# A change to a kernel

A Trainium2 kernel in Tile. Each change is traced through the code before it is run; then its result is given, and at the end why.

## The inputs

From the reference program:

~~~python
D_MODEL = 1024
BATCH = 1
SEQ = 2048
DEPTH = 1
HEAD_DIM = 64
M_HEADS = 4
M_WIDTH = M_HEADS * HEAD_DIM
M_CONV = 4
M_CHUNK = 64
M_NORM_EPS = 1e-6
R_HEADS = 4
R_WIDTH = R_HEADS * HEAD_DIM
R_DECAY_LORA = 32
R_AAA_LORA = 32
R_GATE_LORA = 64
R_LN_EPS = 64e-5
A_HEADS = 4
A_QK_DIM = HEAD_DIM
A_V_DIM = 2 * HEAD_DIM
A_WIDTH = A_HEADS * A_V_DIM
A_BLOCK = 128
A_NORM_EPS = 1e-5
MIX_WIDTH = M_WIDTH + R_WIDTH + A_WIDTH
D_FF = 4 * D_MODEL
NORM_EPS = 1e-6
M_SEGS = (M_WIDTH, M_WIDTH, M_WIDTH, M_WIDTH, M_HEADS, M_HEADS)
R_SEGS = (R_WIDTH, R_WIDTH, R_WIDTH, R_DECAY_LORA, R_AAA_LORA, R_GATE_LORA)
A_SEGS = (A_HEADS * 2 * A_QK_DIM, A_HEADS * 2 * A_QK_DIM, A_WIDTH)
M_PROJ = sum(M_SEGS)
R_PROJ = sum(R_SEGS)
A_PROJ = sum(A_SEGS)
IN_PROJ = M_PROJ + R_PROJ + A_PROJ
kernel_name = 'hybrid_mlstm_rwkv7_diffattn'
_first_inputs = setup_inputs
_narrow_inputs = setup_inputs
~~~

The reference program's inputs, by name, type and shape:

~~~text
x: float32 [1, 2048, 1024]
norm1_g: float32 [1, 1024]
w_in: float32 [1, 1024, 3464]
m_conv_w: float32 [1, 4, 512]
m_conv_b: float32 [1, 512]
m_b_i: float32 [1, 4]
m_b_f: float32 [1, 4]
m_norm_g: float32 [1, 256]
r_mu: float32 [1, 896]
r_w0: float32 [1, 256]
r_w_up: float32 [1, 32, 256]
r_a0: float32 [1, 256]
r_a_up: float32 [1, 32, 256]
r_g_up: float32 [1, 64, 256]
r_k_k: float32 [1, 256]
r_k_a: float32 [1, 256]
r_r_k: float32 [1, 4, 64]
r_ln_g: float32 [1, 256]
r_ln_b: float32 [1, 256]
a_lq1: float32 [1, 64]
a_lk1: float32 [1, 64]
a_lq2: float32 [1, 64]
a_lk2: float32 [1, 64]
a_norm_g: float32 [1, 512]
w_out: float32 [1, 1024, 1024]
norm2_g: float32 [1, 1024]
w_ff_up: float32 [1, 1024, 4096]
w_ff_down: float32 [1, 4096, 1024]
final_g: float32 [1024]
~~~

## The kernel

This version passes the check below. Parts that the changes do not touch are left out, as marked.

~~~python
import math
from contextlib import ExitStack
import numpy as np
import concourse.bass as bass
import concourse.tile as tile
from concourse import mybir
from concourse.masks import make_identity
from concourse._compat import with_exitstack
F32 = mybir.dt.float32
F32R = mybir.dt.float32r
BF16 = mybir.dt.bfloat16
I32 = mybir.dt.int32
# ... lines 13 to 17 left out
P = 128
S = 2048
D = 1024
FF = 4096
KT = 8
T = 512
# ... lines 24 to 26 left out
NPC = 2 * NC
# ... lines 28 to 34 left out
def load(nc, i, out, in_):
    (nc.sync if i % 2 == 0 else nc.scalar).dma_start(out, in_)
class Env:
    pass
# ... lines 39 to 45 left out
def consts(ctx, tc, e, vf, vg, lw, hb, tb, lq, cm):
    e.cp = ctx.enter_context(tc.tile_pool(name="const", bufs=1))
    e.vf = e.cp.tile([P, NV], F32, name="vf")
    with tc.high_priority():
        tc.nc.sync.dma_start(e.vf, vf)
    with tc.tile_pool(name="tmp0", bufs=1) as tp, Lane(tc, 90000):
        consts_(ctx, tc, e, tp, vg, lw, hb, tb, lq, cm)
def consts_(ctx, tc, e, tp, vg, lw, hb, tb, lq, cm):
    nc = tc.nc
    cp = e.cp
    def ct(name, shape, dt=F32):
        return cp.tile(shape, dt, name=name)
# ... lines 58 to 83 left out
    lqt = tp.tile([P, 4, 64], F32, name="lqt")
    nc.scalar.dma_start(lqt, lq.partition_broadcast(P))
    lt = tp.tile([P, 2, 64], F32, name="lamt")
    ls = tp.tile([P, 2], F32, name="lams")
# ... lines 88 to 91 left out
    nc.vector.tensor_tensor(e.nlam, ls[:, 1:2], ls[:, 0:1], ALU.subtract)
# ... lines 93 to 99 left out
    mkf = tp.tile([P, P], F32, name="amkf")
# ... lines 101 to 105 left out
def rsqrt(nc, e, y, x, t):
    nc.gpsimd.tensor_tensor(y, x, e.nhalf[:, 0:x.shape[-1]], ALU.pow)
# ... lines 108 to 110 left out
def bcast_rows(nc, e, dg, ps, col):
    n = col.shape[1]
    d3 = dg.rearrange("p (a b) -> p a b", a=n)
    nc.vector.tensor_tensor(d3, e.ident.unsqueeze(1).to_broadcast([P, n, P]), col.unsqueeze(2).to_broadcast([P, n, P]), ALU.mult)
    nc.tensor.matmul(ps, e.ones, dg, start=True, stop=True)
def norm(tc, e, sp, raw, pp, ptag, src, gofs, emit, w=T, order=range(KT)):
    nc = tc.nc
    n = w // P
    acc = sp.tile([P, T], F32, name="nacc", tag="nacc", bufs=1)[:, :w]
    for k in range(KT):
        if k == 0:
            nc.scalar.activation(acc, src[k], AF.Square)
        else:
            sq = raw()[:, :w]
            nc.scalar.activation(sq, src[k], AF.Square)
            nc.vector.tensor_tensor(acc, acc, sq, ALU.add)
    ps = pp.tile([P, T], F32, name="nps", tag=ptag)
    for tt in range(n):
        nc.tensor.matmul(ps[:, tt:tt + 1], acc[:, tt * P:(tt + 1) * P], e.ones[:, 0:1], start=True, stop=True)
# ... lines 130 to 132 left out
    ps = pp.tile([P, T], F32, name="nps", tag=ptag)[:, :w]
    bcast_rows(nc, e, raw()[:, :w], ps, sm[:, 1])
    nc.scalar.copy(acc, ps)
    for k in order:
        emit(k, src[k], e.vf[:, gofs + k:gofs + k + 1], acc)
def split(nc, hi, lo, src, lo_eng):
    nc.scalar.activation(hi, src, AF.Copy)
    lo_eng.tensor_tensor(lo, src, hi.bitcast(F32), ALU.subtract)
def mm3(nc, out, pairs):
    n = len(pairs)
    for i, (sh, sl, mh, ml) in enumerate(pairs):
# ... lines 144 to 146 left out
class Weights:
    def __init__(s, tc, e, wp, bufs=6, width=512):
        s.tc, s.e, s.wp, s.bufs, s.width = tc, e, wp, bufs, width
    def get(s, src, cols, kt=KT):
        tc, nc = s.tc, s.tc.nc
        w = kt * cols // 4
        kq = kt // 4
        parts = []
        with tc.high_priority():
            for q in range(4):
                raw = s.wp.tile([P, s.width], F32, name="wraw", tag="wraw", bufs=3)
                hi = s.wp.tile([P, s.width], F32R, name="whi", tag="whi", bufs=s.bufs)
                lo = s.wp.tile([P, s.width], F32R, name="wlo", tag="wlo", bufs=s.bufs)
                s.e.dq += 1
                if kq:
                    load(nc, s.e.dq, raw[:, 0:w].rearrange("p (k c) -> p k c", k=kq), src[:, q * kq:(q + 1) * kq, :])
                else:
                    load(nc, s.e.dq, raw[:, 0:w], src[:, q // 2, q % 2 * w:(q % 2 + 1) * w])
                split(nc, hi[:, 0:w], lo[:, 0:w], raw[:, 0:w], nc.gpsimd)
                parts.append((hi, lo))
        def f(k, c0, c1):
            q, o = (k // kq, k % kq * cols) if kq else (2 * k + c0 // w, -(c0 // w) * w)
            return tuple(t[:, o + c0:o + c1] for t in parts[q])
        return f
class Proj:
    def __init__(s, ctx, tc, e, xt, pools):
        s.tc, s.e, s.xt = tc, e, xt
        s.hhi, s.hlo, s.rst, s.rcol = {}, {}, {}, {}
        s.last = e.cp.tile([P, 5], F32, name="last")
        tc.nc.gpsimd.memset(s.last, 0.0)
# ... lines 177 to 180 left out
        s.hp = ctx.enter_context(tc.tile_pool(name="hp", bufs=1))
        s.w = Weights(tc, e, ctx.enter_context(tc.tile_pool(name="wp1", bufs=2)), 5, 528)
        s.xp = ctx.enter_context(tc.tile_pool(name="xp", bufs=2))
        s.pd = ctx.enter_context(tc.tile_pool(name="pd", bufs=2, space=PSUM))
        d, a, m, i, c, l = (s.pd, "pd"), *[(pools[k], k) for k in ("pa", "pm", "pi", "pc", "pl")]
        s.pn, s.more = (l, i), ((d, d, m, m), (a, c, d, d))
    def raw(s, half, c, k):
        x = s.xp.tile([P, T], F32, name="xk", tag="xk", bufs=3)
        load(s.tc.nc, k, x, s.xt[half * 2 + c, k])
        return x
    def first(s, wi, wg):
        with s.tc.using_default_side("right"), s.tc.tile_pool(name="x0", bufs=1) as x0:
            with s.tc.high_priority():
                xs = [[x0.tile([P, T], F32, name=f"x0_{c}{k}") for k in range(KT)] for c in range(2)]
                for c in range(2):
                    for k in range(KT):
                        s.tc.nc.sync.dma_start(xs[c][k], s.xt[c, k])
                for c in range(2):
                    s.scaled(0, c, lambda k: xs[c][k], lambda: x0.tile([P, T], F32, name="sq", tag="sq", bufs=8))
            s.evp = (x0, 8)
            with Lane(s.tc, 1000000):
                s.cols_r(wi, wg, range(2))
            s.evp = (s.ep, 3)
    def ev(s, name="ev", dt=F32, w=T):
        pool, bufs = s.evp
        return pool.tile([P, w], dt, name=name, tag="ev", bufs=bufs)
    def features(s, half, c, known):
        s.half, s.known = half, known
        hi = s.hp.tile([P, KT, T], F32R, name="hhi", tag=f"hhi{c}")
        lo = s.hp.tile([P, KT, T], F32R, name="hlo", tag=f"hlo{c}")
        s.hhi[c], s.hlo[c] = hi, lo
        s.rst[c] = s.xp.tile([P, T], F32, name="nrst", tag=f"nrst{c}", bufs=1)
        return hi, lo, s.rst[c]
    def scaled(s, half, c, src, sq):
        tc, e = s.tc, s.e
        nc = tc.nc
        hi, lo, acc = s.features(half, c, False)
        for k in range(KT):
            x, g = src(k), e.vf[:, V_N1 + k:V_N1 + k + 1]
            nc.scalar.activation(hi[:, k], x, AF.Copy, scale=g)
            nc.vector.scalar_tensor_tensor(lo[:, k], x, g, hi[:, k].bitcast(F32), ALU.mult, ALU.subtract)
        s.keep(half, c)
        s.rcol[c] = s.stats(half, c, src, acc, sq)
    def stats(s, half, c, src, acc, sq=None):
        tc, e = s.tc, s.e
        nc = tc.nc
        for k in range(KT):
            x = src(k)
            if k == 0:
                nc.scalar.activation(acc, x, AF.Square)
            else:
                y = sq() if sq else x
                nc.scalar.activation(y, x, AF.Square)
                nc.vector.tensor_tensor(acc, acc, y, ALU.add)
        pool, tag = s.pn[c if sq else 0]
        with Lane(tc, -10000) if sq else ExitStack():
            ps = pool.tile([P, T], F32, name="nps", tag=tag)
            for tt in range(4):
                nc.tensor.matmul(ps[:, tt:tt + 1], acc[:, tt * P:(tt + 1) * P], e.ones[:, 0:1], start=True, stop=True)
# ... lines 240 to 244 left out
            nc.scalar.copy(acc, ps)
            nc.sync.dma_start(e.rstd[half][c], acc[0:1])
        return sm[:, 1]
    def second(s):
        for c in range(2):
            acc = s.xp.tile([P, T], F32, name="nrs2", tag="nrs2", bufs=1)
            s.stats(1, c, lambda k: s.raw(1, c, k), acc)
# ... lines 252 to 254 left out
    def again(s, half, known):
        nc = s.tc.nc
        with s.tc.high_priority():
            for c in range(2):
                hi, lo, rst = s.features(half, c, known)
                if not known:
                    nc.sync.dma_start(rst, s.e.rstd[half][c].partition_broadcast(P))
                for q in range(4):
                    for t, d in ((hi, 0), (lo, 1)):
                        load(nc, q, t[:, 2 * q:2 * q + 2].bitcast(F32), s.e.feat[half][c][d][:, 2 * q:2 * q + 2])
    def start(s, half):
        nc = s.tc.nc
        with s.tc.high_priority():
            for c in range(2):
                hi, lo, rst = s.features(half, c, True)
                nc.sync.dma_start(rst, s.e.rstd[half][c].partition_broadcast(P))
                for k in range(KT):
                    x = s.raw(half, c, k)
                    nc.vector.scalar_tensor_tensor(x, x, s.e.vf[:, V_N1 + k:V_N1 + k + 1], rst, ALU.mult, ALU.mult)
                    split(nc, hi[:, k], lo[:, k], x, nc.vector if k % 2 else nc.gpsimd)
                s.keep(half, c)
    def feat(s, src, cols, out, pools=None):
        nc = s.tc.nc
        w = s.w.get(src, cols)
        for c in range(2):
            for j in range(0, cols, P):
                m = min(P, cols - j)
                pool, tag = (s.pd, "pd") if pools is None else pools[2 * c + j // P]
                ps = pool.tile([P, T], F32, name="pd", tag=tag)
                mm3(nc, ps[:m], [(*w(k, j, j + m), s.hhi[c][:, k], s.hlo[c][:, k]) for k in range(KT)])
                with s.tc.high_priority():
                    out(j // P, c, ps[:m])
    def token(s, src, dst, gates=None):
        nc = s.tc.nc
        m = 256 if gates is None else 264
        w = s.w.get(src, m)
        for tt in range(8):
# ... lines 292 to 294 left out
            with s.tc.high_priority():
# ... lines 296 to 298 left out
                if gates is not None:
# ... lines 300 to 306 left out
    def hilo(s, dsthi, dstlo):
        nc = s.tc.nc
        def f(j, c, ps):
# ... lines 310 to 316 left out
            nc.vector.tensor_tensor(l_, ps, h_.bitcast(F32), ALU.subtract)
# ... lines 318 to 320 left out
    def shift(s, i, c, ps, dst):
# ... lines 322 to 325 left out
        nc.gpsimd.tensor_copy(t[:, 0:1], s.last[:, i:i + 1])
# ... lines 327 to 331 left out
        nc.gpsimd.tensor_copy(s.last[:, i:i + 1], t[:, T:T + 1])
# ... lines 333 to 348 left out
    def cols_r(s, wi, wg, units):
# ... lines 350 to 353 left out
        for u in units:
            if u < 2:
                s.feat(wi[u], 256, out(u), None if half else s.more[u])
            elif u == 2:
# ... lines 358 to 386 left out
class Rwkv:
    def __init__(s, tc, e, rp, pa, pm, pi, pc):
        s.tc, s.e, s.rp, s.pp = tc, e, rp, dict(pa=pa, pm=pm, pi=pi, pc=pc)
        nc = tc.nc
        G = nc.gpsimd
# ... lines 392 to 408 left out
        for i in range(3):
            xe, xo = t(f"XE{i}", [P, 2, NC, 192]), t(f"XO{i}", [P, 2, NC, 192])
            for h2, x_ in enumerate((xe, xo)):
                b = HS[h2]
                G.tensor_copy(x_[b].rearrange("p a c x -> p (a c) x")[:, :, 128:192], e.ident[b, b].unsqueeze(1).to_broadcast([64, 2 * NC, 64]))
            s.X.append((xe, xo))
        s.n = 0
    def tl(s, name, shape, bufs=1, tag=None):
        return s.rp.tile(shape, F32, name=name, tag=tag or name, bufs=bufs)
    def ps(s, w=512, name="pm"):
        return s.pp[name].tile([P, 512], F32, name=name, tag=name)[:, 0:w]
    def prepare(s, g):
        tc, e, tl, ps = s.tc, s.e, s.tl, s.ps
        nc = tc.nc
        V, A, G, PE = nc.vector, nc.scalar, nc.gpsimd, nc.tensor
# ... lines 424 to 430 left out
        A.activation(lt[0:32], pm_[0:32, 4], AF.Tanh)
        V.tensor_copy(lt[32:64], pm_[32:64, 4])
        A.activation(lt[64:128], pm_[64:128, 4], AF.Tanh, scale=0.5)
        V.tensor_scalar(lt[64:128], lt[64:128], 0.5, 0.5, ALU.mult, ALU.add)
        sig, a = tl("rsig", [P, 2, n]), tl("ra", [P, 2, n], 2)
        for i, dst in enumerate((sig, a)):
# ... lines 437 to 440 left out
            for t in range(2):
                A.activation(dst[:, t], q[:, t * n:(t + 1) * n], AF.Tanh, bias=e.hw[:, 2 * i + t:2 * i + t + 1], scale=0.5)
# ... lines 443 to 446 left out
        for t in range(2):
            A.activation(sq[:, t], k_[:, t], AF.Square, scale=vf[:, V_KK + t:V_KK + t + 1])
# ... lines 449 to 467 left out
        A.activation(E1[:, :, :, 1:65], cum.rearrange("p a (c t) -> p a c t", c=NC), AF.Exp, scale=-EXPMH)
        A.activation(cum, cum, AF.Exp, scale=EXPMH)
        return dict(o=o, p=pm_, lt=lt, a=a, nkk=nkk, E0=cum, E1=E1)
    def scores(s, x):
        tc, e, tl, ps = s.tc, s.e, s.tl, s.ps
        nc = tc.nc
        V, A, G, PE = nc.vector, nc.scalar, nc.gpsimd, nc.tensor
# ... lines 475 to 482 left out
        for h2 in range(2):
            for w, (dst, of) in enumerate(((vr, 1), (vv, 0))):
                for t in range(2):
                    load(nc, w, dst[HS[1 - h2], t], e.rv[of + o:of + o + n, t * P + h2 * 64:t * P + h2 * 64 + 64].rearrange("(c s) i -> s c i", c=NC))
        G.tensor_tensor(vv, vv, vr, ALU.subtract)
# ... lines 488 to 495 left out
        A.copy(gt, q.rearrange("p (c t i) -> p t c i", c=NC, t=2))
# ... lines 497 to 505 left out
        t1 = nkk
        V.scalar_tensor_tensor(t1, nkk, -1.0, a, ALU.mult, ALU.mult)
        V.tensor_tensor(BK[HS[0], :, :, lo_], c4(t1)[HS[0]], E0c[HS[0]], ALU.mult)
        V.tensor_tensor(BK[HS[1], :, :, hi_], c4(t1)[HS[1]], E0c[HS[1]], ALU.mult)
# ... lines 510 to 522 left out
        for t in range(2):
# ... lines 524 to 527 left out
            for h2, X, TK, mk in ((0, XE, TE, s.mE), (1, XO, TO, s.mO)):
# ... lines 529 to 533 left out
                A.copy(TK[:, t], q[:, :, 128:192])
# ... lines 535 to 548 left out
    def invert(s, x):
        tc, e, tl, ps = s.tc, s.e, s.tl, s.ps
        nc = tc.nc
        V, A, G, PE = nc.vector, nc.scalar, nc.gpsimd, nc.tensor
# ... lines 553 to 574 left out
        for w, (src, dr, dst) in enumerate(((v16, vd, Vbd), (T16, td, Tbd))):
            load(nc, w, s.diag(dr), src)
            for h2 in range(2):
                load(nc, w, dst[HS[h2]], dr[h2, :, 0:4096].rearrange("c (s x) -> s c x", s=64))
# ... lines 579 to 597 left out
    def chain(s, x):
        tc, e, tl, ps = s.tc, s.e, s.tl, s.ps
        nc = tc.nc
        V, A, G, PE = nc.vector, nc.scalar, nc.gpsimd, nc.tensor
# ... lines 602 to 604 left out
        A.copy(GE[HS[1]], vv[HS[1]])
        V.tensor_copy(GO[HS[0]], vv[HS[0]])
        A.copy(UE[HS[1]], vv[HS[1]])
# ... lines 608 to 610 left out
        t2 = lambda x: x.rearrange("p (a b) -> p a b", a=2)
        V.tensor_copy(GE[HS[0], :, 0], ST[HS[0]])
        A.copy(GO[HS[1], :, 0], ST[HS[1]])
        for ch in range(NC):
# ... lines 615 to 623 left out
            V.tensor_copy(Z, t2(z))
# ... lines 625 to 627 left out
            V.tensor_copy(UE[HS[0], :, ch], t2(u[HS[0]]))
            A.copy(UO[HS[1], :, ch], t2(u[HS[1]]))
# ... lines 630 to 636 left out
            V.tensor_tensor(sn, t2(w), ST, ALU.add)
# ... lines 638 to 642 left out
            A.copy(Y[:, :, ch], t2(y))
        Yf = Y.rearrange("p a c b -> p (a c) b")
        st = tl("rst", [P, 4, NPC], 2)
        V.tensor_reduce(st[:, 0], Yf, AX.X, ALU.add)
        V.tensor_scalar(st[:, 0], st[:, 0], -1.0 / 64, None, ALU.mult)
        bc = lambda x: x.unsqueeze(2).to_broadcast([P, NPC, 64])
        V.tensor_tensor(Yf, Yf, bc(st[:, 0]), ALU.add)
        ysq = tl("rysq", [P, NPC, 64], tag="ryT")
        A.activation(ysq, Yf, AF.Square)
        V.tensor_reduce(st[:, 1], ysq, AX.X, ALU.add)
        V.tensor_scalar(st[:, 1], st[:, 1], 1.0 / 64, 64e-5, ALU.mult, ALU.add)
        rsqrt(nc, e, st[:, 2], st[:, 1], st[:, 3])
        V.tensor_tensor(Yf, Yf, bc(st[:, 2]), ALU.mult)
# ... lines 656 to 662 left out
    def post(s, x):
        tc, e, tl, ps = s.tc, s.e, s.tl, s.ps
# ... lines 665 to 672 left out
        for t in range(2):
            nc.scalar.copy(yT[:, :, t].rearrange("p h (c t) -> p c h t", c=NC),
# ... lines 675 to 677 left out
class Mlstm:
    def __init__(s, tc, e, mp, pm, p2):
        s.tc, s.e, s.mp, s.pm, s.p2 = tc, e, mp, pm, p2
    def tl(s, name, shape, bufs=1, tag=None):
        return s.mp.tile(shape, F32, name=name, tag=tag or name, bufs=bufs)
    def ps(s, w=512):
        return s.pm.tile([P, 512], F32, name="pl", tag="pl")[:, 0:w]
    def gates(s, half):
        tc, e = s.tc, s.e
        nc = tc.nc
        V, A, G, PE = nc.vector, nc.scalar, nc.gpsimd, nc.tensor
        t_ = lambda n, tag=None: s.tl(n, [32, P], tag=tag)
        gi, gf, z, z2, acc = t_("gi", "mdx"), t_("gf", "mo"), t_("gz", "mh"), t_("gz2", "mkw"), t_("gacc", "mva")
        q = s.ps(256)
        for i, g in enumerate((gi, gf)):
# ... lines 693 to 695 left out
        A.activation(z, z, AF.Exp)
# ... lines 697 to 700 left out
        V.tensor_scalar(acc, z2, 1.0 / 17, None, ALU.mult)
        for k in range(7, 0, -1):
            V.scalar_tensor_tensor(acc, acc, 1.0 / (2 * k + 1), z2, ALU.add, ALU.mult)
        V.scalar_tensor_tensor(acc, acc, 1.0, z, ALU.add, ALU.mult)
        V.tensor_scalar(acc, acc, -2.0, None, ALU.mult)
        V.scalar_tensor_tensor(gf, gf, 0.0, acc, ALU.min, ALU.add)
# ... lines 707 to 709 left out
        V.tensor_tensor(u, gi, b, ALU.subtract)
# ... lines 711 to 734 left out
        A.activation(rows[:, 1], s.Mt, AF.Exp, bias=mc[:, 0:1], scale=-1.0)
        V.tensor_tensor(rows[:, 2], b, s.Mt, ALU.add)
        A.activation(rows[:, 2], rows[:, 2], AF.Exp, scale=-1.0)
        A.activation(rows[:, 3], u, AF.Exp, bias=mc[:, 1:2])
        A.activation(mc[:, 2:3], mc[:, 0:1], AF.Exp, bias=mc[:, 1:2])
# ... lines 740 to 747 left out
    def run(s, half, ch):
        tc, e = s.tc, s.e
        nc = tc.nc
        V, A, G, PE = nc.vector, nc.scalar, nc.gpsimd, nc.tensor
        tl, ps = s.tl, s.ps
# ... lines 753 to 756 left out
        bc = lambda x, m: x.unsqueeze(2).to_broadcast([P, x.shape[1], m])
# ... lines 758 to 765 left out
        A.activation(ob, ob, AF.Tanh, scale=0.5)
# ... lines 767 to 772 left out
        G.affine_select(dx, dx, [[0, 4], [1, P]], ALU.is_ge, NEG, base=0, channel_multiplier=-1)
        A.activation(dx, dx, AF.Exp)
# ... lines 775 to 808 left out
        A.activation(sq, hm, AF.Square)
# ... lines 810 to 820 left out
        A.copy(yT.rearrange("p a n -> p (a n)"), q)
        nc.sync.dma_start(e.mixT[oo // T][0:256, oo % T:oo % T + n].rearrange("(t p) n -> p t n", p=P), yT)
class Attention:
    def __init__(s, ctx, tc, e):
        s.tc, s.e = tc, e
        s.kp = ctx.enter_context(tc.tile_pool(name="akv", bufs=1))
        s.sp = ctx.enter_context(tc.tile_pool(name="asb", bufs=2))
# ... lines 828 to 833 left out
    def run(s, ck):
        e, kp, sp, pS, pT, pO = s.e, s.kp, s.sp, s.pS, s.pT, s.pO
        nc = s.tc.nc
        V, A, G, PE = nc.vector, nc.scalar, nc.gpsimd, nc.tensor
# ... lines 838 to 840 left out
        for h in range(4):
            Kst, Q = [], []
            for c in range(2):
# ... lines 844 to 848 left out
                Kst.append(k)
                qq = []
                for w, src in enumerate((e.aqh, e.aql)):
                    t = kp.tile([P, T], F32R, name="Qd", tag=f"Qd{c}{w}")
                    nc.sync.dma_start(t[0:64].bitcast(F32), src[qhf][h][r, qo:qo + T])
                    nc.sync.dma_start(t[64:128].bitcast(F32), src[qhf][h][r, qo:qo + T])
                    qq.append(t)
                Q.append(qq)
# ... lines 857 to 862 left out
            for ii in range(4):
# ... lines 864 to 867 left out
                ks = list(range(0, n, T)) + [n]
# ... lines 869 to 871 left out
                for c in range(2):
                    E = sp.tile([P, S], F32, name="E", tag=f"E{c}", bufs=2 - c)
                    mb = sp.tile([P, 4], F32, name="mb", tag="mb")
                    for j in range(nb):
# ... lines 876 to 878 left out
                        last = j == nb - 1
                        PE.matmul(s_[:, :k1 - k0], Q[c][0][:, qs], Kst[c][:, k0:k1], start=True, stop=False)
                        PE.matmul(s_[:, :k1 - k0], Q[c][1][:, qs], Kst[c][:, k0:k1], start=False, stop=not last)
                        if last:
# ... lines 883 to 890 left out
                    A.activation(E[:, :n], E[:, :n], AF.Exp, bias=nm, accum_out=l)
                    Es.append(E)
                    ls.append(l)
# ... lines 894 to 899 left out
                for j in range((n + T - 1) // T):
# ... lines 901 to 905 left out
                    A.copy(pt[:, :w], t_[:, :w])
# ... lines 907 to 911 left out
                A.activation(sq, osb[:, ii], AF.Square, accum_out=ss[:, ii:ii + 1])
# ... lines 913 to 922 left out
            A.copy(ot, t_)
            nc.sync.dma_start(e.mixT[ck][512 + h * P:512 + (h + 1) * P], ot)
class Tail:
    def __init__(s, ctx, tc, e, xt, wo, wu, wd, out):
        s.tc, s.e, s.xt, s.wo, s.wu, s.wd, s.out = tc, e, xt, wo, wu, wd, out
# ... lines 928 to 932 left out
        s.hp = p(s.hctx, "th", bufs=10)
        s.ap = p(s.actx, "ta", bufs=2)
        s.pd = p(ctx, "pdt", bufs=2, space=PSUM)
        s.py = p(ctx, "pyt", bufs=2, space=PSUM)
    def slot(s, g, dt=F32):
        return (s.xp if g < 4 else s.xp2).tile([P, T], dt, name="x", tag=f"x{g}", bufs=4)
    def hl(s, pool=None):
        pool = pool or s.hp
        return (pool.tile([P, T], F32R, name="hh", tag="hh"), pool.tile([P, T], F32R, name="hl", tag="hl"))
    def raw(s):
        return s.np.tile([P, T], F32, name="traw", tag="traw", bufs=3)
    def load(s, c, pool=None):
        nc = s.tc.nc
        m = []
        for k in range(KT):
            r = s.raw()
            load(nc, k, r, s.e.mixT[c][k * P:(k + 1) * P])
            t = s.hl(pool)
            split(nc, t[0], t[1], r, nc.vector)
            m.append(t)
        return m
    def outproj(s, c, m, x2, g, pd=None, keep=None):
        nc = s.tc.nc
        for u in range(4):
            w = s.w.get(s.wo[u], 256)
            for j in range(2):
                d = 2 * u + j
                xr = s.raw()
                load(nc, d, xr, s.xt[c, d])
                ps = (pd or s.pd).tile([P, T], F32, name="pd", tag="pd")
                mm3(nc, ps, [(*w(k, j * P, (j + 1) * P), m[k][0], m[k][1]) for k in range(KT)])
                t = s.slot(g[d // 4])
                with s.tc.high_priority():
                    nc.vector.tensor_tensor(t, ps, xr, ALU.add)
                    if keep:
                        nc.sync.dma_start(keep[d], t)
                x2.append(t)
            yield u
    def hidden(s, x2):
        nc = s.tc.nc
        h2 = []
        def emit(k, src, g, rst):
            r = s.raw()
            nc.vector.scalar_tensor_tensor(r, src, g, rst, ALU.mult, ALU.mult)
            t = s.hl()
            split(nc, t[0], t[1], r, nc.vector if k % 2 else nc.gpsimd)
            h2.append(t)
        with s.tc.high_priority():
            norm(s.tc, s.e, s.np, s.raw, s.pd, "pd", x2, V_N2, emit)
        return h2
    def ffn(s, x2, h2):
# ... lines 984 to 986 left out
        def up(fb):
            w = s.w.get(s.wu[fb], 256)
            ah = s.ap.tile([P, 2, T], F32R, name="ah", tag="ah")
            al = s.ap.tile([P, 2, T], F32R, name="al", tag="al")
            for j in range(2):
                ps = s.pd.tile([P, T], F32, name="pd", tag="pd")
                mm3(nc, ps, [(*w(k, j * P, (j + 1) * P), h2[k][0], h2[k][1]) for k in range(KT)])
                with tc.high_priority():
                    r = s.raw()
                    nc.scalar.activation(r, ps, AF.Relu)
                    nc.scalar.activation(r, r, AF.Square)
                    split(nc, ah[:, j], al[:, j], r, nc.vector)
            acts[fb] = (ah, al)
        def down(fb):
            w = s.w.get(s.wd[fb], 1024, kt=2)
            ah, al = acts.pop(fb)
            for d in range(KT):
                ps = s.py.tile([P, T], F32, name="py", tag="py")
                mm3(nc, ps, [(*w(j, d * P, (d + 1) * P), ah[:, j], al[:, j]) for j in range(2)])
                with tc.high_priority():
                    nc.vector.tensor_tensor(x2[d], ps, x2[d], ALU.add)
        up(0)
        yield 0
        for fb in range(1, FB):
            up(fb)
            yield fb
            down(fb - 1)
        yield FB
        down(FB - 1)
    def final(s, c, x2, pool):
        nc = s.tc.nc
        def emit(k, src, g, rst):
            if k in pool:
                nc.scalar.activation(src, src, AF.Copy, scale=g)
                nc.gpsimd.tensor_tensor(src, src, rst, ALU.mult)
            else:
                nc.vector.scalar_tensor_tensor(src, src, g, rst, ALU.mult, ALU.mult)
            load(nc, k, s.out[c, :, k], src)
# ... lines 1025 to 1030 stand in the diff
    def bank(s, i):
        pool, tag = s.banks[i]
        return pool.tile([P, T], F32, name=tag, tag=tag)
    def prod(s, ps, sh, sl, mv, start):
        mm = s.tc.nc.tensor.matmul
        mm(ps, sh, mv[0], start=start, stop=False, skip_group_check=True)
        mm(ps, sh, mv[1], start=False, stop=False, skip_group_check=True)
        mm(ps, sl, mv[0], start=False, stop=True, skip_group_check=True)
    def rms(s, x):
        nc, tl = s.tc.nc, s.tl
        norm(s.tc, s.e, tl.np, tl.raw, tl.pd, "pd", x, V_N2,
             lambda k, src, g, rst: nc.vector.scalar_tensor_tensor(src, src, g, rst, ALU.mult, ALU.mult), order=(0, 4, 1, 5, 2, 6, 3, 7))
    def cut(s, x, pairs, engs):
        nc = s.tc.nc
# ... lines 1045 to 1057 stand in the diff
            s.rms(x3)
            b11, b21, b12, b22 = x2[:4], x2[4:], x3[:4], x3[4:]
            t2, t3, t1, t4 = [], [], [], []
# ... lines 1061 to 1218 stand in the diff
    nc = tc.nc
    e = Env()
    e.dq = 0
    consts(ctx, tc, e, vf, vg, lw, hb, tb, lq, cm)
    e.dp = ctx.enter_context(tc.tile_pool(name="scr", bufs=1, space=DRAM))
    def scr(name, shape):
        return e.dp.tile(shape, F32, name=name)
    def grid(name, m, shape):
        return [[scr(f"{name}{h}_{i}", shape) for i in range(m)] for h in range(2)]
    e.prT = scr("prT", [P, 5, S])
    e.rstd = [[scr(f"rstd{h}{c}", [1, T]) for c in range(2)] for h in range(2)]
    e.feat = [[scr(f"feat{h}{c}", [2, P, KT, T]) for c in range(2)] for h in range(2)]
    e.rv = scr("rv", [S + 1, 256])
    e.qkT = scr("qkT", [P, 4, S])
    e.rscr = [[scr(f"{n}{i}", [2, NPC, 4160]) for n in ("nd", "vd", "td")] for i in range(3)]
# ... lines 1234 to 1240 stand in the diff
    e.state = State(tc, keep)
    NG = HALF // RC
    mctx = ExitStack()
    lctx, actx = ExitStack(), ExitStack()
    with tc.using_default_side("right"):
        pa = mctx.enter_context(tc.tile_pool(name="pa", bufs=1, space=PSUM))
        pm = mctx.enter_context(tc.tile_pool(name="pm", bufs=2, space=PSUM))
        pc = mctx.enter_context(tc.tile_pool(name="pc", bufs=1, space=PSUM))
        pi = mctx.enter_context(tc.tile_pool(name="pi", bufs=1, space=PSUM))
        pl = mctx.enter_context(tc.tile_pool(name="pl", bufs=1, space=PSUM))
    pr = Proj(lctx, tc, e, xt, dict(pa=pa, pm=pm, pi=pi, pc=pc, pl=pl))
    pr.first(wi, wg)
    with tc.using_default_side("right"), tc.tile_pool(name="zp", bufs=1) as zp:
        z = zp.tile([P, 260], F32, name="z")
        nc.gpsimd.memset(z, 0.0)
        for i in range(3):
            for x in e.rscr[i][1:]:
                nc.sync.dma_start(x.rearrange("h c x -> (h c x)").rearrange("(p y) -> p y", p=P), z)
        nc.sync.dma_start(e.rv[0:1], z[0:1, 0:256])
    with tc.using_default_side("right"):
        rp = mctx.enter_context(tc.tile_pool(name="rp", bufs=1))
        mp = mctx.enter_context(tc.tile_pool(name="mp", bufs=1))
    rw = Rwkv(tc, e, rp, pa, pm, pi, pc)
    ml = Mlstm(tc, e, mp, pl, pa)
    xs = {}
    tc.cur_priority = 1000000
    pr.cols_r(wi, wg, range(2, 4))
    pr.second()
    pr.cols_m(wi, wm)
    at = lambda it, k: Lane(tc, 100000 + it * 2000 + k * 300)
    for it in range(2 * NG + 5):
# ... lines 1272 to 1275 left out
        if it >= 5:
            with at(it, 5):
                rw.post(xs.pop(it - 5))
        if it < 2 * NG:
            with at(it, 3):
                xs[it] = rw.prepare(it)
        if 0 <= it - 3 < 2 * NG:
            with at(it, 0):
                rw.chain(xs[it - 3])
        if 0 <= it - 2 < 2 * NG:
            with at(it, 1):
                rw.invert(xs[it - 2])
        if 0 <= it - 1 < 2 * NG:
            with at(it, 2):
                rw.scores(xs[it - 1])
# ... lines 1291 to 1295 left out
    pr.again(0, False)
    pr.cols_a(wi)
    mctx.close()
    with tc.using_default_side("right"):
        attn = Attention(actx, tc, e)
    for c in range(2):
        attn.run(c)
    pr.again(1, True)
    pr.cols_a(wi)
    lctx.close()
    for c in range(2, 4):
        attn.run(c)
    if dbg is not None:
        for c in range(4):
            nc.sync.dma_start(dbg["mixT"][:, c * T:(c + 1) * T], e.mixT[c])
    if upto < 3:
        actx.close()
        return
    tl = Tail(ctx, tc, e, xt, wo, wu, wd, out)
    x0, x1, x2, x3 = [], [], [], []
    for _ in tl.outproj(0, tl.load(0), x0, (0, 1)):
        pass
    h0 = tl.hidden(x0)
    for fb in tl.ffn(x0, h0):
        if fb == 15:
            m1 = tl.load(1)
        if fb == 16:
            for _ in tl.outproj(1, m1, x1, (2, 3)):
                pass
            h1 = tl.hidden(x1)
    rctx = ExitStack()
# ... lines 1327 to 1333 stand in the diff
                wr = ctx.enter_context(tc.tile_pool(name="wr", bufs=1))
# ... lines 1335 to 1354 stand in the diff
    wr2 = ctx.enter_context(tc.tile_pool(name="wr2", bufs=1))
    ap = ctx.enter_context(tc.tile_pool(name="acc", bufs=1))
    with tc.using_default_side("right"):
        ar = ctx.enter_context(tc.tile_pool(name="au", bufs=5))
    wn.down(ap, ar, wr2)
def layout(inputs):
    f = {k: np.asarray(v) for k, v in inputs.items()}
    c = np.ascontiguousarray
    xt = c(f["x"][0].T.reshape(KT, P, 4, T).transpose(2, 0, 1, 3))
    w = f["w_in"][0]
    MQ, MV, MI, R0, A0 = 0, 512, 1024, 1032, 1032 + 896
    def unit(cols):
        return cols.reshape(KT, P, -1).transpose(1, 0, 2)
    us = [w[:, R0 + 256 * i:R0 + 256 * (i + 1)] for i in range(3)]
    us += [w[:, MQ + 256 * i:MQ + 256 * (i + 1)] for i in range(3)]
    us += [w[:, A0 + 256 * i:A0 + 256 * (i + 1)] for i in range(6)]
    wi = c(np.stack([unit(u) for u in us]))
    wg = c(unit(w[:, R0 + 768:R0 + 896]))
    wm = c(unit(w[:, MQ + 768:MI + 8]))
    wo = c(np.stack([unit(f["w_out"][0][:, 256 * i:256 * (i + 1)]) for i in range(4)]))
    wu = c(np.stack([unit(f["w_ff_up"][0][:, 256 * i:256 * (i + 1)]) for i in range(16)]))
    wd = c(f["w_ff_down"][0].reshape(16, 2, P, D).transpose(0, 2, 1, 3))
    def fcol(v):
        return v.reshape(-1, P).T
    vf = c(np.concatenate([
        fcol(f["norm1_g"][0]), fcol(f["norm2_g"][0]), fcol(f["final_g"]), fcol(f["r_mu"][0]), fcol(f["r_w0"][0]),
        fcol(f["r_a0"][0]), fcol(f["r_k_k"][0]), fcol(f["r_k_a"][0]), fcol(f["r_r_k"][0].reshape(-1)),
        fcol(f["m_conv_w"][0].reshape(-1)), fcol(f["m_conv_b"][0])], axis=1))
    vg = c(np.repeat(np.stack([f["m_b_i"][0], f["m_b_f"][0]], axis=1), 8, axis=0))
    gu = f["r_g_up"][0].reshape(64, 2, 2, 64).transpose(0, 2, 1, 3).reshape(64, 256)
    lw = c(np.concatenate([f["r_w_up"][0], f["r_a_up"][0], gu]))
# ... lines 1386 to 1394 left out
    return dict(xt=xt, wi=wi, wg=wg, wm=wm, wo=wo, wu=wu, wd=wd, vf=vf, vg=vg, lw=lw, hb=hb, tb=tb, lq=lq, cm=cm)
def kernel(**inputs):
# ... lines 1397 to 1402 left out
    for name, a in arrs.items():
        arrays[f"in_{name}"] = a
        args.append(nc.dram_tensor(f"in_{name}", a.shape, mybir.dt.from_np(a.dtype), kind="ExternalInput").ap())
    args.append(nc.dram_tensor("out_0", (4, P, KT, T), F32, kind="ExternalOutput").ap())
# ... lines 1407 to 1411 left out
~~~

## The check

Each version is built for the chip and then run in the instruction-level simulator with its race detector on. The run must end, and the outputs must be finite and agree with the reference within bounds. A version can fail by a data race, a semaphore race, a deadlock, NaN or inf, wrong values, a read of memory that it has not written, or a refusal by the build. The simulator fills memory that was never written with NaN and refuses most reads of bytes that still belong to an earlier tile. Tile gives a tile its slot at its first write; tiles of one tag take their slots in the order in which the code first writes them, while other ready work may be reordered; a deadlock over slots is found when the kernel is built.

## Change 1, to the kernel above

~~~diff
--- before.py
+++ after.py
@@ -1025,6 +1025,8 @@
         with s.tc.high_priority():
             norm(s.tc, s.e, s.np, s.raw, s.pd, "pd", x2, V_FG, emit)
 class Wino:
+    NEW = (0, 1, 4)
+    BANK = (0, 1, 0, 1, 2, 1, 2)
     def __init__(s, tl, wr, pq):
         s.tl, s.tc, s.e, s.wr = tl, tl.tc, tl.e, wr
         s.banks = [(tl.pd, "pd"), (tl.py, "py"), (pq[0], "pd"), (pq[1], "pd")]
@@ -1045,13 +1047,13 @@
         for i, (t, p) in enumerate(zip(x, pairs)):
             split(nc, p[0], p[1], t, engs[i % len(engs)])
         return pairs
-    def first(s, x2, hp):
+    def first(s, x2):
         nc = s.tc.nc
         with s.tc.high_priority():
             s.rms(x2)
-            s.b11 = s.cut(x2[:4], [s.tl.hl(hp) for _ in range(4)], (nc.vector, nc.gpsimd))
-            s.b21 = s.cut(x2[4:], [s.tl.hl(hp) for _ in range(4)], (nc.vector, nc.gpsimd))
-    def second(s, x2, x3, tp):
+            s.b11 = s.cut(x2[:4], [s.tl.hl() for _ in range(4)], (nc.vector, nc.gpsimd))
+            s.b21 = s.cut(x2[4:], [s.tl.hl() for _ in range(4)], (nc.vector, nc.gpsimd))
+    def second(s, x2, x3, hp, tp):
         nc, tl = s.tc.nc, s.tl
         V, G = nc.vector, nc.gpsimd
         with s.tc.high_priority():
@@ -1061,158 +1063,153 @@
             for k in range(4):
                 G.tensor_tensor(b12[k], b22[k], b12[k], ALU.subtract)
                 V.tensor_tensor(b11[k], b12[k], b11[k], ALU.add)
-                t2 += s.cut(b11[k:k + 1], [tl.hl()], (V,))
+                t2 += s.cut(b11[k:k + 1], [tl.hl(hp)], (V,))
             for k in range(4):
-                t3 += s.cut(b12[k:k + 1], [tl.hl()], (G, V))
+                t3 += s.cut(b12[k:k + 1], [tl.hl(hp)], (G, V))
+            for k in range(4):
+                G.tensor_tensor(b21[k], b21[k], b11[k], ALU.subtract)
+                t4 += s.cut(b21[k:k + 1], [tl.hl(tp)], (V,))
             for k in range(4):
                 V.tensor_tensor(b12[k], b22[k], b11[k], ALU.subtract)
                 t1 += s.cut(b12[k:k + 1], [(tl.slot(2, F32R), tl.slot(3, F32R))], (V,))
-            for k in range(4):
-                G.tensor_tensor(b21[k], b21[k], b11[k], ALU.subtract)
-                t4 += s.cut(b21[k:k + 1], [tl.hl(tp)], (V,))
             c22 = s.cut(b22, [tl.hl(), tl.hl()] + [(tl.slot(1, F32R), tl.slot(1, F32R)) for _ in range(2)], (G, V))
-        s.ops = [s.b11, s.b21, t2, t3, t1, t4, c22]
-    def factors(s, ring, bufs, a, eng):
-        nc = s.tc.nc
-        def new():
-            return ring.tile([P, 1024], F32, name="wr", tag="wr", bufs=bufs)
-        def ld(x):
-            t = new()
-            s.e.dq += 1
-            load(nc, s.e.dq, t.rearrange("p (k c) -> p k c", k=x.shape[1]), x)
-            return t
-        a11 = ld(a[0])
+        s.ops = [s.b11, t2, s.b21, t3, t1, t4, c22]
+    def blocks(s, ring, bufs, a):
+        r = []
+        for i in (0, 2, 3, None, 1):
+            t = ring.tile([P, 1024], F32, name="wr", tag="wr", bufs=bufs)
+            r.append(t)
+            if i is not None:
+                s.e.dq += 1
+                load(s.tc.nc, s.e.dq, t.rearrange("p (k c) -> p k c", k=a[i].shape[1]), a[i])
+        return r
+    def factors(s, v, engs):
+        a11, s3, a22, s2, a12 = v
         yield a11
-        a12 = ld(a[1])
+        engs[0].tensor_tensor(s3, a11, s3, ALU.subtract)
+        engs[1].tensor_tensor(s2, a22, s3, ALU.subtract)
+        yield s2
         yield a12
-        s3, a22 = ld(a[2]), ld(a[3])
-        s2 = new()
-        eng.tensor_tensor(s3, a11, s3, ALU.subtract)
-        eng.tensor_tensor(s2, a22, s3, ALU.subtract)
-        yield s2
         yield s3
         s1, s4 = s3, s2
-        eng.tensor_tensor(s1, s2, a11, ALU.add)
-        eng.tensor_tensor(s4, a12, s2, ALU.subtract)
+        engs[1].tensor_tensor(s1, s2, a11, ALU.add)
+        engs[0].tensor_tensor(s4, a12, s2, ALU.subtract)
         yield s1
         yield a22
         yield s4
-    def unit(s, x, eng, shape):
+    def unit(s, x, eng, kt=0):
         wp = s.tl.w.wp
         hi = wp.tile([P, T], F32R, name="whi", tag="whi", bufs=6)
         lo = wp.tile([P, T], F32R, name="wlo", tag="wlo", bufs=6)
-        h3, l3 = [t.rearrange("p (k c) -> p k c", k=shape) if shape else t for t in (hi, lo)]
+        h3, l3 = [t.rearrange("p (k c) -> p k c", k=kt) if kt else t for t in (hi, lo)]
         split(s.tc.nc, h3, l3, x, eng)
         return hi, lo
     def up(s):
         tc, nc, tl, e = s.tc, s.tc.nc, s.tl, s.e
         V, A = nc.vector, nc.scalar
         for fb in range(8):
-            f = s.factors(s.wr, 6, [tl.wu[fb + 8 * m][:, 4 * k:4 * k + 4] for m in range(2) for k in range(2)], V)
-            ps = [[None] * 3 for _ in range(2)]
-            c1, u2, u3 = [[None] * 2 for _ in range(3)]
-            def put(m, c, x, r):
-                A.activation(r, x, AF.Relu)
-                A.activation(r, r, AF.Square)
-                nc.sync.dma_start(e.act[c][m], r)
-            for p in range(7):
-                b = (0, 0, 1, 1, 2, 1, 2)[p]
-                new = p in (0, 2, 4)
-                with tc.high_priority():
-                    w = next(f).rearrange("p (k c) -> p k c", k=4)
-                    w = [s.unit(w[:, :, q * P:(q + 1) * P], nc.gpsimd, 4) for q in range(2)]
-                for q in range(2):
-                    if new:
-                        ps[q][b] = s.bank(1 + b)
-                    o = ps[q][b]
+            with tc.high_priority():
+                w = s.blocks(s.wr, 6, [tl.wu[fb + 8 * m][:, 4 * k:4 * k + 4] for m in range(2) for k in range(2)])
+            for q in range(2):
+                f = s.factors([t.rearrange("p (k c) -> p k c", k=4)[:, :, q * P:(q + 1) * P] for t in w], (V, V))
+                ps, b = [None] * 3, {}
+                m = 2 * fb + q
+                def relu2(p, x, r):
+                    A.activation(r, x, AF.Relu)
+                    A.activation(r, r, AF.Square)
+                    b[p] = r
+                def put(p, x):
+                    nc.sync.dma_start(e.act[p][m], x)
+                for p in range(7):
+                    with tc.high_priority():
+                        h, l = s.unit(next(f), nc.gpsimd, 4)
+                    if p in s.NEW:
+                        ps[s.BANK[p]] = s.bank(1 + s.BANK[p])
+                    o = ps[s.BANK[p]]
                     for k in range(4):
-                        s.prod(o, w[q][0][:, k * P:(k + 1) * P], w[q][1][:, k * P:(k + 1) * P], s.ops[p][k], new and k == 0)
-                    m = 2 * fb + q
+                        s.prod(o, h[:, k * P:(k + 1) * P], l[:, k * P:(k + 1) * P], s.ops[p][k], p in s.NEW and k == 0)
                     with tc.high_priority():
                         if p == 0:
-                            c1[q] = tl.slot(0)
-                            A.copy(c1[q], o)
-                        elif p in (2, 3):
-                            t = tl.slot(4)
-                            V.tensor_tensor(t, o, c1[q], ALU.add)
-                            (u2 if p == 2 else u3)[q] = t
+                            c1 = tl.slot(0)
+                            A.copy(c1, o)
+                        elif p == 1:
+                            u2 = tl.slot(0)
+                            V.tensor_tensor(u2, o, c1, ALU.add)
+                        elif p == 2:
+                            relu2(0, o, tl.slot(4))
+                            put(0, b[0])
+                        elif p == 3:
+                            u3 = tl.slot(4)
+                            V.tensor_tensor(u3, o, c1, ALU.add)
                         else:
                             r = tl.slot(5)
-                            if p == 1:
-                                put(m, 0, o, r)
-                            else:
-                                V.tensor_tensor(r, o, {4: u3, 5: c1, 6: u2}[p][q], ALU.add)
-                                put(m + 16 * (p != 6), p != 5, r, r)
+                            V.tensor_tensor(r, o, {4: u3, 5: c1, 6: u2}[p], ALU.add)
+                            relu2(p, r, r)
+                            if p < 6:
+                                put({4: 6, 5: 2}[p], r)
+                with tc.high_priority():
+                    b11, b22, b21, b12 = b[0], b[4], b[5], b[6]
+                    t1 = tl.raw()
+                    V.tensor_tensor(b12, b22, b12, ALU.subtract)
+                    put(3, b12)
+                    V.tensor_tensor(b11, b12, b11, ALU.add)
+                    put(1, b11)
+                    V.tensor_tensor(t1, b22, b11, ALU.subtract)
+                    put(4, t1)
+                    V.tensor_tensor(b21, b21, b11, ALU.subtract)
+                    put(5, b21)
     def down(s, ap, ar, wr2):
         tc, nc, tl, e = s.tc, s.tc.nc, s.tl, s.e
         V, A, G = nc.vector, nc.scalar, nc.gpsimd
-        grp = [0, 2, 3, 4, 5]
+        grp = [2, 3, 0, 4, 5]
         acc = [[ap.tile([P, T], F32, name="acc", tag=f"a{p}{q}") if p < 6 else tl.slot(1) for q in range(4)] for p in range(7)]
         with tc.high_priority():
-            for p, c, d in ((1, 0, 0), (5, 0, 4), (6, 1, 0)):
+            for p, c, d in ((2, 0, 0), (5, 0, 4), (6, 1, 0)):
                 for q in range(4):
                     load(nc, q, acc[p][q], e.x2d[c][d + q])
-        def features(st):
-            def ld(g, c, m):
-                x = [tl.slot(g) for _ in range(4)]
-                for k in range(4):
-                    load(nc, k, x[k], e.act[c][m + k])
-                return x
-            g = grp
-            m = 4 * st
-            b11 = ld(g[0], 0, m)
-            yield b11
-            b12, b22, b21 = ld(g[1], 1, m), ld(g[2], 1, m + 16), ld(g[3], 0, m + 16)
-            grp[:] = [g[4], g[1], g[3], g[0], g[2]]
-            yield b21
+        def four(src, again=True):
+            g = grp.pop(0)
+            if again:
+                grp.append(g)
+            x = [tl.slot(g) for _ in range(4)]
             for k in range(4):
-                V.tensor_tensor(b12[k], b22[k], b12[k], ALU.subtract)
-                V.tensor_tensor(b11[k], b12[k], b11[k], ALU.add)
-            yield b11
-            yield b12
-            for k in range(4):
-                V.tensor_tensor(b12[k], b22[k], b11[k], ALU.subtract)
-            yield b12
-            for k in range(4):
-                V.tensor_tensor(b11[k], b21[k], b11[k], ALU.subtract)
-            yield b11
-            yield b22
+                load(nc, k, x[k], src[k])
+            return x
         for st in range(4):
             last = st == 3
-            x = features(st)
-            f = [s.factors(r, n, [tl.wd[2 * st + i + 8 * k][:, :, T * m:T * m + T] for m in range(2) for k in range(2)], G)
-                 for i, (r, n) in enumerate(((s.wr, 6), (wr2, 5)))]
+            with tc.high_priority():
+                f = [s.factors(s.blocks(r, b, [tl.wd[2 * st + i + 8 * k][:, :, T * m:T * m + T] for m in range(2) for k in range(2)]), (G, V))
+                     for i, (r, b) in enumerate(((s.wr, 6), (wr2, 5)))]
+            ps = {}
             for p in range(7):
                 with tc.high_priority():
-                    xs, ws = next(x), [next(i) for i in f]
-                ps = [s.bank(q) for q in range(4)]
+                    x, ws = four(e.act[p][4 * st:4 * st + 4]), [next(i) for i in f]
+                set_ = s.BANK[p] % 2
+                if p in s.NEW:
+                    ps[set_] = [s.bank(q) for q in range(4)]
+                o = ps[set_]
                 for k in range(4):
                     with tc.high_priority():
-                        w = s.unit(ws[k // 2][:, k % 2 * T:k % 2 * T + T], G, 0)
+                        w = s.unit(ws[k // 2][:, k % 2 * T:k % 2 * T + T], G)
                         b = (ar.tile([P, T], F32R, name="uh", tag="uh"), ar.tile([P, T], F32R, name="ul", tag="ul"))
-                        split(nc, b[0], b[1], xs[k], V)
+                        split(nc, b[0], b[1], x[k], V)
                     for q in range(4):
-                        s.prod(ps[q], w[0][:, q * P:(q + 1) * P], w[1][:, q * P:(q + 1) * P], b, k == 0)
+                        s.prod(o[q], w[0][:, q * P:(q + 1) * P], w[1][:, q * P:(q + 1) * P], b, p in s.NEW and k == 0)
                 with tc.high_priority():
                     if last and p == 0:
-                        x22 = [tl.slot(grp[4]) for _ in range(4)]
-                        for q in range(4):
-                            load(nc, q, x22[q], e.x2d[1][4 + q])
+                        x22 = four(e.x2d[1][4:], False)
                     for q in range(4):
-                        a = acc[p][q]
-                        if st == 0 and p in (0, 2, 3, 4):
-                            A.copy(a, ps[q])
+                        a = [t[q] for t in acc]
+                        if st == 0 and p in (0, 1, 3, 4):
+                            A.copy(a[p], o[q])
                             continue
+                        V.tensor_tensor(a[p], o[q], a[p], ALU.add)
                         if last:
-                            for i in {1: (0,), 2: (0,), 3: (2,), 5: (3,), 6: (2, 4)}.get(p, ()):
-                                G.tensor_tensor(a, a, acc[i][q], ALU.add)
-                            if p == 4:
-                                G.tensor_tensor(x22[q], x22[q], acc[3][q], ALU.add)
-                        V.tensor_tensor(a, ps[q], a, ALU.add)
-                        if last and p == 4:
-                            V.tensor_tensor(x22[q], x22[q], a, ALU.add)
+                            for y, z, eng in {0: ((x22[q], a[0], G), (a[5], a[0], G)), 1: ((a[1], a[0], V), (a[6], a[1], G)),
+                                              3: ((x22[q], a[3], V),), 4: ((x22[q], a[4], V),)}.get(p, ()):
+                                eng.tensor_tensor(y, y, z, ALU.add)
                 if last and p == 5:
-                    tl.final(2, acc[1] + acc[5], range(8))
+                    tl.final(2, acc[2] + acc[5], (1, 4, 7))
         tl.final(3, acc[6] + x22, (2, 4, 7))
 @with_exitstack
 def tile_hybrid_layer(ctx: ExitStack, tc: tile.TileContext, xt, wi, wg, wm, wo, wu, wd, vf, vg, lw, hb, tb, lq, cm, out, dbg=None, upto=9):
@@ -1234,7 +1231,7 @@
     e.mvo = [scr(f"mvo{h}", [HALF, 512]) for h in range(2)]
     e.aqh, e.aql, e.akh, e.akl = [grid(n, 4, [P, HALF]) for n in ("aqh", "aql", "akh", "akl")]
     e.av = [scr(f"av{h}", [HALF, 512]) for h in range(2)]
-    e.act = [[scr(f"act{c}_{m}", [P, T]) for m in range(FF // P)] for c in range(2)]
+    e.act = [[scr(f"act{c}_{m}", [P, T]) for m in range(FF // P // 2)] for c in range(7)]
     e.x2d = [[scr(f"x2d{c}_{d}", [P, T]) for d in range(KT)] for c in range(2)]
     e.mixT = [scr(f"mixT{c}", [D, T]) for c in range(4)]
     keep = ctx.enter_context(tc.tile_pool(name="keep", bufs=1))
@@ -1327,7 +1324,7 @@
     for fb in tl.ffn(x1, h1):
         if fb == 0:
             tl.final(0, x0, (2, 5))
-        if fb == 12:
+        if fb == 8:
             actx.close()
             with tc.using_default_side("right"):
                 pq = [ctx.enter_context(tc.tile_pool(name=f"pq{i}", bufs=2, space=PSUM)) for i in range(2)]
@@ -1335,20 +1332,21 @@
                 tl.xp2 = ctx.enter_context(tc.tile_pool(name="tx2", bufs=1))
                 hp2 = rctx.enter_context(tc.tile_pool(name="th2", bufs=8))
             op = tl.outproj(2, tl.load(2, hp2), x2, (0, 1), pq[0], e.x2d[0])
+        if 8 < fb < 12:
+            next(op)
+        if fb == 12:
+            list(op)
+            wn = Wino(tl, wr, pq)
+            wn.first(x2)
+            op = tl.outproj(3, tl.load(3, hp2), x3, (4, 5), pq[1], e.x2d[1])
         if 12 < fb < 15:
             next(op)
         if fb == 15:
             list(op)
-            wn = Wino(tl, wr, pq)
-            wn.first(x2, hp2)
-            m3 = tl.load(3)
-        if fb == 16:
-            for _ in tl.outproj(3, m3, x3, (4, 5), None, e.x2d[1]):
-                pass
     tl.final(1, x1, (2, 5))
     tl.actx.close()
     tp = tl.hctx.enter_context(tc.tile_pool(name="tp", bufs=4))
-    wn.second(x2, x3, tp)
+    wn.second(x2, x3, hp2, tp)
     wn.up()
     tl.hctx.close()
     rctx.close()
~~~

### Trace

1. Hunks in order.
 - `Wino` gains `NEW`, `BANK`.
 - `first` takes its eight hi/lo pairs from `tl.hl()` (pool `th`, tags hh/hl, bufs 10) instead of `th2`.
 - `second` takes t2, t3 from `hp` (th2), moves t4 ahead of t1, and reorders `s.ops`.
 - `blocks` is new, `factors` yields in a new order, and `unit` renames an argument.
 - `up` works per 128-column half q and writes seven operand arrays `e.act[p][m]`.
 - `down` reads those arrays and accumulates products in PSUM over two bank sets; `acc`, `grp` and `final(2)` change.
 - `e.act` becomes 7 x 16 tiles of [P, T].
 - The driver opens the pools at fb 8, calls `wn.first` and load(3, hp2) at fb 12, and passes `hp2` to `second`.

2. Weight factors. `blocks` walks `(0, 2, 3, None, 1)`, giving a11, a21, a22, an unwritten tile and a12; `a11, s3, a22, s2, a12 = v` matches. Then s3 = a11-a21, s2 = a22-s3 = a21+a22-a11, s1 = s2+a11 = a21+a22 and s4 = a12-s2. Does s1 overwrite s3 too early? It is written only after `yield s3`, whose `unit` has been traced by then. s4 overwrites s2 after s1 has read it. Is s2 read unwritten? `engs[1].tensor_tensor(s2, a22, s3, ...)` precedes `yield s2`. In `up` each q writes its own 128-column slice before reading it, so the other slice being unwritten at q=0 does no harm.

3. Feature operands. In `second`, b12 becomes t3 = b22-b12, b11 becomes t2 = t3+b11, t4 = b21-t2, t1 = b22-t2. t1 overwrites b12 after t3 has been cut. The move of t4 reads only b21 and t2, which t1 leaves alone. `s.ops = [b11, t2, b21, t3, t1, t4, c22]` pairs with a11, s2, a12, s3, s1, a22, s4. Both lists were permuted alike.

4. `up` sums. Bank 0: p0 starts with a11·b11 and p2 adds a12·b21, so the bank holds C11. Bank 1: p1 starts with s2·t2, u2 = that + c1; p3 adds s3·t3, u3 = bank + c1; p5 adds a22·t4 (t4 carries the minus), so bank + c1 = C21. Bank 2: p4 starts, + u3 = C22; p6 adds s4·b22, + u2 = C12. Does a start clear a partial sum? Each tile is 512 fp32, a whole 2 KiB bank, and the Trainium skill's PSUM page says a first matmul clears the bits of its own bank only. Reads by ACT or DVE between p0 and p2 leave the bits set, so p2 accumulates.

5. Who writes `e.act`? p2 puts 0 (b11); p4 puts 6 (b22); p5 puts 2 (b21); the closing block puts 3 (t3), 1 (t2), 4 (t1), 5 (t4). All seven are written for m = 2fb+q: fb=0 gives 0, 1; fb=3 gives 6, 7; fb=7 gives 14, 15. `put(0, b[0])` reads b11 before it is overwritten, and `put(2)` likewise with b21; both are tile accesses that Tile orders. Down reads `e.act[p][4 * st:4 * st + 4]`, at most 12..15, and `ws[k // 2]` is block 2(2st+i)+k%2. The indices agree.

6. Slots in `up`. x0: c1, u2. x4: b[0], u3. x5: three tiles. Four buffers each. At q=1, p4 takes the fourth x5 slot and p5 waits for the q=0 C22 tile, whose last reader is the t1 subtraction of q=0, earlier in the code. x0, x4, x5 previously held x2[:4] and x3, all finished in `second`. x1 holds two c22 pairs, x2/x3 hold t1. `tl.raw()` serves t1; `final(3)` uses the same pool later, so it is open.

7. `down` banks. set_ runs 0,1,0,1,0,1,0, with new tiles at p0, p1, p4. Four tags with two buffers make eight banks. p4 needs the p0 tile gone after the p2 evacuation, which is earlier. The next st's p0 needs the p1 tile gone after p5; its p1 needs the p4 tile gone after p6. `final(2)` at p5 of the last trip takes a "pd" tile while p4's tile lives on to p6; the p1 tile's slot is free. No cycle.

8. `down` sums. acc[2] = x2d[0][0:4] + C11. acc[5] = x2d[0][4:] + (s2t2+s3t3+a22t4), plus a[0] at the last p0, when a[0] is already complete. At the last p1 a[1] gains a[0], then a[6] gains a[1]; p6 adds s1t1+s4b22, giving C12. At st 0 the copied set (0, 1, 3, 4) is exactly the accumulators that were not loaded. The dictionary names x22 only under `if last`, after its assignment at p0. GpSimd touches SBUF only, and each VectorE add has at most one PSUM input. `grp` rotates five groups; x22 is the 23rd pop, which is group 0, and it is not returned.

9. The weight rings. wr2 has five buffers and one st uses five. The next st's a11 waits for this st's a11, last read at p4's s1; a12 and s2 free by p6. All those reads come earlier in the code.

10. The riskiest place is fb 12. `wn.first` wants eight `th` pairs while h1 holds eight of ten until up(15). Two pairs fit; the third waits for up(13..15). Does anything in those wait on the blocked cuts? They need wraw, whi/wlo, traw, pd, ah/al. `rms` uses traw and pd, but its emits finish before the cuts and need no th tile. load(3, hp2) uses traw and th2, freed by outproj(2), complete through `list(op)`. outproj(3) uses pq[1] and slots 4, 5. Nothing reads b11/b21 pairs before `wn.up()`. So the cuts wait on up(15) and nothing up(15) needs waits on them; other ready work may overtake.

11. Capacities later: `th` holds eight + two c22 = 10; `th2` holds four t2 + four t3 = 8, with m3 finished at `list(op)` on fb 15; `tp` holds four. Generator trips: fb 9, 10, 11 then list; fb 13, 14 then list. Chunk 2 is complete before `first`, and its x2d stores precede the in-place norm.

12. Weighing: algebra, indices and PSUM groups agree, and every new read has a writer. The riskiest new access is the early `tl.hl()` in `first`; it closes on h1's last read in `up(fb)` for fb 15, which depends on no blocked cut. The remaining doubt is the builder's handling of that long slot wait. The forecast is a pass.

Verdict before the run: it passes the check (chance of passing: 83 in 100).

### Result

The version passed the check.

## Why change 1 passed

A near version deadlocked:

~~~text
DeadlockException: Deadlock detected!
Tile x_30135 (needed by I-30139, InstDMACopy from kernel.py::36) is waiting for a slot of tag 'x0' of pool 'tx' (bufs=4); all of that tag's slots are held by x_29715, x_29716, x_29717, x_29718.
Tile whi_30333 (needed by I-30335, InstActivation from kernel.py::139) is waiting for a slot of tag 'whi' (without tag= or offset=, a tile's tag is its name) of pool 'tw' (bufs=6); all of that tag's slots are held by whi_30143, whi_30163, whi_30183, whi_30203, whi_30293, whi_30313.
If the tiles on a line above must be live at the same time, raise bufs= for their tag or give some of them another tag.
[cut]
~~~

From that version to this one:

~~~diff
--- before.py
+++ after.py
@@ -1162,5 +1162,5 @@
         tc, nc, tl, e = s.tc, s.tc.nc, s.tl, s.e
         V, A, G = nc.vector, nc.scalar, nc.gpsimd
-        n = 0
+        grp = [2, 3, 0, 4, 5]
         acc = [[ap.tile([P, T], F32, name="acc", tag=f"a{p}{q}") if p < 6 else tl.slot(1) for q in range(4)] for p in range(7)]
         with tc.high_priority():
@@ -1168,8 +1168,8 @@
                 for q in range(4):
                     load(nc, q, acc[p][q], e.x2d[c][d + q])
-        def four(src):
-            nonlocal n
-            g = (2, 3, 0, 4, 5)[n % 5]
-            n += 1
+        def four(src, again=True):
+            g = grp.pop(0)
+            if again:
+                grp.append(g)
             x = [tl.slot(g) for _ in range(4)]
             for k in range(4):
@@ -1198,5 +1198,5 @@
                 with tc.high_priority():
                     if last and p == 0:
-                        x22 = four(e.x2d[1][4:])
+                        x22 = four(e.x2d[1][4:], False)
                     for q in range(4):
                         a = [t[q] for t in acc]
~~~

The rotation of slot groups in the last trip of `down` is where it could break. `x22` is taken once, after `p == 0`, and lives until `tl.final(3, acc[6] + x22, (2, 4, 7))`, after p6.

Three trips of seven pops and one more make 22, so `x22` is the 23rd request: group 0. In the near version the index was `(2, 3, 0, 4, 5)[n % 5]`. With n = 22 `x22` gets group 0; p1 to p4 get 4, 5, 2, 3; p5 (n = 27, 27 % 5 = 2) gets group 0 again. All four `x0` slots are held by `x22`, and their release needs the last `final`, which needs p6 and so p5's turn.

The message fits: a load from `kernel.py::36` waits for tag `x0`, held by four consecutive ids x_29715 to x_29718, likely `x22`. The `whi` line is likely the backlog: weight units behind products that cannot run.

`four(e.x2d[1][4:], False)` leaves group 0 out of `grp`, so p1 to p6 take 4, 5, 2, 3, 4, 5. A wait then falls on a group already read. The rule, slots held until the tile's last access, is shown by the message.

On a chip. No chip run of this version is shown, and a pass in the simulator leaves that open.

The trace in hindsight. Step 8 came closest to the deciding line: "x22 is the 23rd pop, which is group 0, and it is not returned" recounts correctly. It stopped there, without running p1 to p6 over the four groups left, which is what the near version's run turns on. Step 12 ranked the early `tl.hl()` in `first` as the riskiest access instead. The pass settles, for the build, its doubt over that long slot wait, and also the slot and bank counts of steps 6, 7, 9 and 11.

To carry over. When a rotating set of slot groups also supplies one tile group that outlives the rotation, run the rotation to the last trip and check that no later request lands on the held group before its final reader.
